# A change to a kernel

A Trainium2 kernel in Tile for eight cores. Each change is traced through the code before it is run; then its result is given, and at the end why.

## The inputs

From the reference program:

~~~python
D_MODEL = 1024
BATCH = 1
SEQ = 256
DEPTH = 2
N_MEM = 256
MLSTM_HEADS = 4
MLSTM_HEAD_DIM = D_MODEL // 16
MLSTM_WIDTH = MLSTM_HEADS * MLSTM_HEAD_DIM
MLSTM_CHUNK = 64
MLSTM_CONV = 4
CONF_CHANNELS = D_MODEL // 4
CONF_KERNEL = 31
FOX_HEADS = 8
FOX_HEAD_DIM = D_MODEL // 16
FOX_WIDTH = FOX_HEADS * FOX_HEAD_DIM
FOX_BLOCK = 128
MIX_WIDTH = MLSTM_WIDTH + CONF_CHANNELS + FOX_WIDTH
XATTN_HEADS = 4
XATTN_HEAD_DIM = D_MODEL // 8
XATTN_WIDTH = XATTN_HEADS * XATTN_HEAD_DIM
D_FF = ((8 * D_MODEL // 3) + 255) // 256 * 256
N_EXPERTS = 8
TOP_K = 2
EXPERT_FF = D_FF
N_DENSE_LAYERS = (DEPTH + 1) // 2
N_MOE_LAYERS = DEPTH // 2
EPS = 1e-6
IN_SPLITS = (2 * MLSTM_WIDTH, MLSTM_WIDTH, MLSTM_WIDTH, MLSTM_HEADS, MLSTM_HEADS,
             2 * CONF_CHANNELS, FOX_WIDTH, FOX_WIDTH, FOX_WIDTH, FOX_HEADS)
IN_WIDTH = sum(IN_SPLITS)
IN_SPLIT_IDX = tuple(int(i) for i in np.cumsum(IN_SPLITS)[:-1])
kernel_name = "hybrid_mlstm_conformer_fox_moe_block"
~~~

The reference program's inputs, by name, type and shape, before any split over the cores:

~~~text
x: bfloat16 [1, 256, 1024]
mem: bfloat16 [1, 256, 1024]
norm_mix_w: bfloat16 [2, 1024]
w_in: bfloat16 [2, 1024, 3088]
mlstm_conv_w: bfloat16 [2, 4, 512]
mlstm_conv_b: bfloat16 [2, 512]
mlstm_b_i: bfloat16 [2, 4]
mlstm_b_f: bfloat16 [2, 4]
mlstm_norm_w: bfloat16 [2, 256]
conf_conv_w: bfloat16 [2, 31, 256]
conf_conv_b: bfloat16 [2, 256]
conf_ln_w: bfloat16 [2, 256]
conf_ln_b: bfloat16 [2, 256]
fox_b_f: bfloat16 [2, 8]
w_out: bfloat16 [2, 1024, 1024]
norm_xattn_w: bfloat16 [2, 1024]
norm_mem_w: bfloat16 [2, 1024]
xattn_w_q: bfloat16 [2, 1024, 512]
xattn_w_kv: bfloat16 [2, 1024, 1024]
xattn_w_o: bfloat16 [2, 512, 1024]
norm_ffn_w: bfloat16 [2, 1024]
ffn_w_gate: bfloat16 [1, 1024, 2816]
ffn_w_up: bfloat16 [1, 1024, 2816]
ffn_w_down: bfloat16 [1, 2816, 1024]
router_w: bfloat16 [1, 1024, 8]
moe_w_gate: bfloat16 [1, 8, 1024, 2816]
moe_w_up: bfloat16 [1, 8, 1024, 2816]
moe_w_down: bfloat16 [1, 8, 2816, 1024]
norm_final_w: bfloat16 [1024]
~~~

## The kernel

This version passes the check below. Parts that the changes do not touch are left out, as marked.

~~~python
import concourse.bass as bass
from concourse import mybir
F32 = mybir.dt.float32
BF = mybir.dt.bfloat16
H = mybir.dt.float16
ALU = mybir.AluOpType
ACTF = mybir.ActivationFunctionType
AX = mybir.AxisListType
GROUPS = [list(range(8))]
ALL8 = ("core_a", "core_b", "hbm")
EPS = 1e-6
DEPTH = 5
def input_shard_spec():
    return {
        "ffn_w_gate": (None, None, ALL8),
        "ffn_w_up": (None, None, ALL8),
        "ffn_w_down": (None, ALL8, None),
        "moe_w_gate": (None, ALL8, None, None),
        "moe_w_up": (None, ALL8, None, None),
        "moe_w_down": (None, ALL8, None, None),
        "fox_b_f": (None, ALL8),
        "mlstm_b_f": (None, ("core_a", "core_b")),
        "mlstm_b_i": (None, ("core_a", "core_b")),
        "mlstm_norm_w": (None, ALL8),
        "conf_conv_w": (None, None, ALL8),
        "conf_conv_b": (None, ALL8),
    }
class ConfNorm:
    def __init__(self, kern, c):
        self.kern, self.c = kern, c
    def center(self):
        kern, c = self.kern, self.c
        mu = kern.ps([32, 32])
        for r in range(8):
            kern.mm(mu[:], kern.cmean[:], c[:, r], r == 0, r == 7)
        self.xc = kern.wt([32, 8, 32], F32, "xc")
        kern.nc.vector.tensor_tensor(out=self.xc[:], in0=c[:], in1=mu[:].unsqueeze(1).to_broadcast([32, 8, 32]), op=ALU.subtract)
    def square(self):
        kern = self.kern
        self.sqb = kern.wt([32, 8, 32], BF, "sqb")
        kern.nc.scalar.activation(self.sqb[:], self.xc[:], ACTF.Square)
    def weigh(self, l):
        kern, xc = self.kern, self.xc
        va = self.va = kern.ps([32, 32])
        for r in range(8):
            kern.mm(va[:], kern.cmean[:], self.sqb[:, r], r == 0, r == 7)
        kern.nc.vector.tensor_tensor(out=xc[:], in0=xc[:], in1=kern.ln[:, 0, l].unsqueeze(2).to_broadcast([32, 8, 32]), op=ALU.mult)
    def finish(self, l):
        kern, nc, xc = self.kern, self.kern.nc, self.xc
        rs = kern.wt([32, 32], F32, "lnrs")
        kern.rstd(rs[:], self.va[:])
        nc.vector.tensor_tensor(out=xc[:], in0=xc[:], in1=rs[:].unsqueeze(1).to_broadcast([32, 8, 32]), op=ALU.mult)
        nc.vector.tensor_tensor(out=xc[:], in0=xc[:], in1=kern.ln[:, 1, l].unsqueeze(2).to_broadcast([32, 8, 32]), op=ALU.add)
class Kernel:
    def __init__(self, tc, ins, outs):
        self.tc, self.nc, self.ins, self.out = tc, tc.nc, ins, outs[0]
        self.sw = 0
        self.pieces = []
    def ps(self, shape, dt=F32):
        return self.psum.tile(shape, dt, tag="ps", name="ps")
    TAGS = {"hall": "big0", "send": "big1", "rx": "big0", "hallk": "big1", "rv": "big0", "res": "big1",
            "sw_e0": "eb", "sw_e1": "ec", "sel": "Pf", "selg": "Pm", "sg": "pt", "hsplit": "E", "h32": "fq",
            "xc": "xw", "sqb": "rsq", "lne": "ec", "xP": "Pf", "xPT": "pt", "fin": "hg", "yb": "hg", "yT": "pay", "onesf": "eb", "zb": "ec"}
    def wt(self, shape, dt, name, bufs=None, pool=None):
        kw = {} if bufs is None else {"bufs": bufs}
        return (pool or self.work).tile(shape, dt, tag=self.TAGS.get(name, name), name=name, **kw)
    def mm(self, out, lhsT, rhs, start, stop):
        return self.nc.tensor.matmul(out, lhsT, rhs, start=start, stop=stop)
    def tp(self, out, in_, n):
        ident = self.identh if in_.dtype == H else self.identb
        return self.nc.tensor.transpose(out, in_, ident[0:n, 0:n])
    def warm(self, n):
        for _ in range(n):
            self.mm(self.idle[:], self.zero[:, 0:128], self.zero[:], True, True)
    def after(self, inst, other):
        if other is None:
            return inst
        self.tc.add_manual_dep(
            inst.ins, other.ins.name,
            mybir.DependencyInfo(mybir.DependencyClass.Sync, mybir.DependencyReason.DATA),
            reason="order")
        return inst
    def exchange(self, dst, src, pat, kind, sizes=None, warm=12):
        tc = self.tc
        with tc.collective(replica_groups=GROUPS, shared_outs=[dst], sems=1) as cc:
            (r,) = cc.sems
            inc = cc.remote_dma_broadcast_einops(dst, src, remote_sem=r, sizes=sizes, **{kind: pat})
            cc.wait_inc(r, inc, acquire=[dst])
        self.warm(warm)
    def sigmoid(self, e, x):
        act = self.nc.scalar.activation
        act(e, x, ACTF.Exp, scale=-1.0)
        act(e, e, ACTF.Ln, bias=1.0)
        return act(e, e, ACTF.Exp, scale=-1.0)
    def stream(self, dst, src):
        i = self.nc.sync.dma_start(out=dst, in_=src)
        if len(self.pieces) >= DEPTH:
            self.after(i, self.pieces[-DEPTH])
        self.pieces.append(i)
    def rstd(self, out, x, scale=1.0):
        self.nc.scalar.activation(out, x, ACTF.Ln, scale=scale, bias=self.epsc[0:x.shape[0]])
        self.last_act = self.nc.scalar.activation(out, out, ACTF.Exp, scale=-0.5)
        return self.last_act
    def table(self, name):
        with self.tc.issue_after(self.last_act.ins):
            self.nc.scalar.preload_act_table_set(name)
    def consts(self):
        nc, C = self.nc, self.const
        self.epsc = C.tile([128, 1], F32, name="epsc")
        nc.vector.memset(self.epsc[:], EPS)
        ones = self.const.tile([128, 128], F32, name="onesf")
        nc.vector.memset(ones[:], 1.0)
        self.onef = ones[0:1, 0:1]
        self.zero = C.tile([128, 256], BF, name="zero")
        nc.vector.memset(self.zero[:], 0.0)
        self.idle = self.psum.tile([128, 256], F32, tag="idle", name="idle", bufs=1)
        self.warm(18)
        def ident(nm, dt):
            t = C.tile([128, 128], dt, name=nm)
            setattr(self, nm, t)
            nc.gpsimd.affine_select(out=t[:], in_=ones[:], pattern=[[-1, 128]], base=0,
                                    channel_multiplier=1, compare_op=ALU.is_equal, fill=0.0)
        ident("identh", H)
        ident("identb", BF)
        self.onesb = C.tile([128, 128], BF, name="onesb")
        nc.vector.memset(self.onesb[:], 1.0)
        self.tri = C.tile([128, 256], BF, name="tri")
        nc.vector.memset(self.tri[:], 1.0)
        self.dmean = C.tile([128, 128], BF, name="dmean")
        nc.vector.memset(self.dmean[:], 1.0 / 1024)
        self.cmean = C.tile([32, 32], BF, name="cmean")
        nc.vector.memset(self.cmean[:], 1.0 / 256)
        self.glu = C.tile([128, 288], H, name="glu")
        nc.vector.memset(self.glu[:], 0.0)
        self.xb = C.tile([128, 260], H, name="xb")
        nc.vector.memset(self.xb[:], 0.0)
        self.vv = C.tile([128, 2, 129], H, name="vv")
        nc.vector.memset(self.vv[:, :, 128:129], 1.0)
        self.fqk = C.tile([128, 2, 256], H, name="fqk")
        nc.vector.memset(self.fqk[:], 0.0)
        nc.vector.memset(self.fqk[64:65, 0], 1.0)
        nc.vector.memset(self.fqk[96:97, 0], 1.0)
        def rest():
            nc.gpsimd.affine_select(out=self.tri[:, 0:128], in_=self.onesb[:], pattern=[[1, 128]], base=0,
                                    channel_multiplier=-1, compare_op=ALU.is_ge, fill=0.0)
            self.maskt = C.tile([128, 128], BF, name="maskt")
            nc.gpsimd.affine_select(out=self.maskt[:], in_=self.zero[:, 0:128], pattern=[[1, 128]], base=0,
                                    channel_multiplier=-1, compare_op=ALU.is_ge, fill=1.0e30)
            self.maskb = C.tile([128, 128], BF, name="maskb")
            nc.gpsimd.affine_select(out=self.maskb[:], in_=self.zero[:, 0:128], pattern=[[-1, 128]], base=0,
                                    channel_multiplier=1, compare_op=ALU.is_ge, fill=-1.0e30)
        return rest
    def late_consts(self):
        nc, C = self.nc, self.const
        self.tris = C.tile([128, 128], BF, name="tris")
        nc.gpsimd.tensor_sub(self.tris[:], self.tri[:, 0:128], self.identb[:])
        self.iota = C.tile([128, 128], F32, name="iota")
        nc.gpsimd.iota(self.iota[:], pattern=[[1, 128]], base=0, channel_multiplier=0,
                       allow_small_or_imprecise_dtypes=True)
    def first_params(self, rest):
        nc, C, ins = self.nc, self.const, self.ins
        r0 = self.wt([16, 128], BF, "rows0", pool=self.early)
        nc.scalar.dma_start(out=r0[0:16], in_=ins["norm_mix_w"][:, :].rearrange("l (k p) -> (l k) p", p=128))
        nwm = self.nwm = C.tile([128, 2, 32], BF, name="nwm")
        cb = self.cb = C.tile([1, 2, 32], BF, name="cb")
        nc.scalar.dma_start(out=nwm[:], in_=ins["mlstm_norm_w"][:, :].partition_broadcast(128))
        nc.scalar.dma_start(out=cb[:], in_=ins["conf_conv_b"][:, :].unsqueeze(0))
        r0m = self.wt([8, 128], BF, "rows0m", pool=self.early)
        r1 = self.wt([24, 128], BF, "rows1", pool=self.early)
        nc.vector.memset(r1[:], 0.0)
        q, pid = nc.gpsimd, self.pid_pool
        gb = self.gb = C.tile([128, 3, 2], BF, name="gb")
        mb = self.mb = C.tile([1, 2, 128], BF, name="mb")
        for j in range(2):
            c = bass.ds((pid // 2) * 64 + 256 * j, 64)
            q.dma_start(out=r1[16:24, 64 * j:64 * j + 64], in_=ins["mlstm_conv_w"][:, :, c].rearrange("l t c -> (l t) c"))
        for l in range(2):
            w = ins["conf_conv_w"][l].flatten()
            q.dma_start(out=r1[8 * l:7 + 8 * l], in_=w[0:896].rearrange("(g f) -> g f", f=128))
            q.dma_start(out=r1[7 + 8 * l:8 + 8 * l, 0:96], in_=w[896:992].unsqueeze(0))
        rest()
        for j, n in enumerate(("fox_b_f", "mlstm_b_i", "mlstm_b_f")):
            q.dma_start(out=gb[:, j], in_=ins[n][:, 0].partition_broadcast(128))
        for j in range(2):
            c = bass.ds((pid // 2) * 64 + 256 * j, 64)
            q.dma_start(out=mb[:, :, 64 * j:64 * j + 64], in_=ins["mlstm_conv_b"][:, c].unsqueeze(0))
        q.dma_start(out=r0m[:], in_=ins["norm_mem_w"][bass.ds(pid // 4, 1)].rearrange("o (k p) -> (o k) p", p=128))
        self.md, self.cd, self.nw = {}, {}, {}
        def norms():
            p = self.ps([128, 16], BF)
            self.tp(p[:], r0[0:16], 16)
            c0 = C.tile([128, 16], F32, name="cols0")
            nc.vector.tensor_copy(c0[:, 0:16], p[:])
            for l in range(2):
                self.nw["norm_mix_w", l] = c0[:, 8 * l:8 * l + 8]
        def mem_norm():
            p = self.ps([128, 8], BF)
            self.tp(p[:], r0m[:], 8)
            self.nmem = C.tile([128, 8], F32, name="colsm")
            nc.vector.tensor_copy(self.nmem[:], p[:])
        self.mem_norm_w = mem_norm
        def taps():
            p = self.ps([128, 24], BF)
            self.tp(p[:], r1[:], 24)
            c1 = C.tile([128, 24], F32, name="cols1")
            nc.vector.tensor_copy(c1[:], p[:])
            self.cw = c1[:, 0:16].rearrange("p (l g) -> p l g", l=2)
            self.mc = c1[:, 16:24].rearrange("p (l t) -> p l t", l=2)
            self.id4 = C.tile([128, 32], BF, name="id4")
            with nc.allow_low_precision("one nonzero term"):
                nc.vector.tensor_reduce(out=self.id4[:], in_=self.identb[:].rearrange("p (j c) -> p c j", j=4), axis=AX.X, op=ALU.add)
        return norms, taps
    def more_params(self):
        nc, C, ins = self.nc, self.const, self.ins
        q = nc.gpsimd
        r2 = self.wt([40, 128], BF, "rows2", pool=self.early)
        for r, nm in ((0, "norm_xattn_w"), (16, "norm_ffn_w")):
            q.dma_start(out=r2[r:r + 16], in_=ins[nm][:, :].rearrange("l (k p) -> (l k) p", p=128))
        q.dma_start(out=r2[32:40], in_=ins["norm_final_w"][:].rearrange("(k p) -> k p", p=128))
        r3 = self.wt([32, 32], BF, "rows3", pool=self.early)
        q.dma_start(out=r3[0:16], in_=ins["conf_ln_w"][:, :].rearrange("l (r c) -> (l r) c", c=32))
        q.dma_start(out=r3[16:32], in_=ins["conf_ln_b"][:, :].rearrange("l (r c) -> (l r) c", c=32))
        def finish():
            p = self.ps([128, 40], BF)
            self.tp(p[:], r2[:], 40)
            c2 = C.tile([128, 40], F32, name="cols2")
            nc.vector.tensor_copy(c2[:], p[:])
            for r, nm in ((0, "norm_xattn_w"), (16, "norm_ffn_w")):
                for l in range(2):
                    self.nw[nm, l] = c2[:, r + 8 * l:r + 8 * l + 8]
            self.nw["norm_final_w", 0] = c2[:, 32:40]
            p3 = self.ps([32, 32], BF)
            self.tp(p3[:], r3[:], 32)
            c3 = C.tile([32, 2, 2, 8], F32, name="cols3")
            nc.vector.tensor_copy(c3[:].rearrange("p a b c -> p (a b c)"), p3[:])
            self.ln = c3
        return finish
    def late_params(self):
        nc, C, ins = self.nc, self.const, self.ins
        self.router = C.tile([128, 8, 8], BF, name="router")
        nc.sync.dma_start(out=self.router[:], in_=ins["router_w"][0].rearrange("(k p) e -> p k e", p=128))
    def diag(self, l, eng):
        nc, C = self.nc, self.const
        md = self.md[l] = C.tile([128, 4, 128], BF, name=f"md{l}")
        eng.tensor_tensor(out=md[:], in0=self.identb[:].unsqueeze(1).to_broadcast([128, 4, 128]),
                          in1=self.mc[:, l].unsqueeze(2).to_broadcast([128, 4, 128]), op=ALU.mult)
        cd = self.cd[l] = C.tile([128, 8, 32], BF, name=f"cd{l}")
        nc.gpsimd.tensor_tensor(out=cd[:], in0=self.id4[:].unsqueeze(1).to_broadcast([128, 8, 32]),
                                in1=self.cw[:, l].unsqueeze(2).to_broadcast([128, 8, 32]), op=ALU.mult)
    def mixer_weights(self, l, hook=None):
        nc, T, pid = self.nc, self.trunk, self.pid_sp
        w = self.ins["w_in"]
        d = {n: T.tile([128, 8, c], BF, tag="w" + n, name="w" + n) for n, c in (("A", 128), ("B", 128), ("C", 64), ("D", 169))}
        h = pid // 2
        for n, c0, off, c in (("D", 160, pid + 3080, 1), ("D", 161, None, 8), ("D", 64, h * 64 + 512, 64),
                              ("D", 0, pid * 64 + 2568, 64), ("D", 128, pid * 32 + 768, 32),
                              ("C", 0, pid * 32 + 1032, 32), ("C", 32, pid * 32 + 1288, 32),
                              ("B", 0, h * 64, 64), ("B", 64, h * 64 + 256, 64),
                              ("A", 0, pid * 64 + 1544, 64), ("A", 64, pid * 64 + 2056, 64)):
            if n == "C" and c0 == 0 and hook:
                hook()
            cols = bass.ds(off, c) if off is not None else slice(1024, 1032)
            self.stream(d[n][:, :, c0:c0 + c], w[l, :, cols].rearrange("(k p) c -> p k c", p=128))
        return d
    def load_wout(self, l):
        w = self.trunk.tile([128, 8, 1024], BF, tag="wout", name="wout")
        src = self.ins["w_out"][l]
        for lo, n, base, step in ((0, 32, 256, 2), (32, 32, 0, 2), (64, 64, 512, 1)):
            v = src[base:base + 8 * n, :].rearrange("(r c) d -> c r d", c=n)
            for r in range(0, 8, step):
                self.stream(w[lo:lo + n, r:r + step], v[:, r:r + step])
        return w
    def load_xattn(self, l):
        wq = self.xpool.tile([128, 8, 512], BF, tag="wq", name="wq")
        wo = self.xpool.tile([128, 4, 1024], BF, tag="wo", name="wo")
        q = self.ins["xattn_w_q"][l].rearrange("(k p) c -> p k c", p=128)
        for k in range(8):
            self.stream(wq[:, k], q[:, k])
        o = self.ins["xattn_w_o"][l].rearrange("(k p) c -> p k c", p=128)
        for k in range(4):
            for j in (0, 512):
                self.stream(wo[:, k, j:j + 512], o[:, k, j:j + 512])
        return wq, wo
    def load_x(self):
        nc = self.nc
        self.xin = self.wt([128, 2, 1024], BF, "xin", pool=self.early)
        xv = self.ins["x"][0].rearrange("(t p) d -> p t d", p=128)
        for t in range(2):
            nc.sync.dma_start(out=self.xin[:, t], in_=xv[:, t])
    def token_ss(self, src, on_act):
        nc = self.nc
        ss = self.wt([128, 1], F32, "ss", bufs=4)
        junk = self.wt([128, 1024], BF, f"junk{on_act}", pool=self.early)
        if on_act:
            nc.scalar.activation(junk[:], src, ACTF.Square, accum_out=ss[:])
        else:
            nc.vector.tensor_tensor_reduce(out=junk[:], in0=src, in1=src, scale=1.0, scalar=0.0, op0=ALU.mult, op1=ALU.add, accum_out=ss[:])
        return ss
    def token_rms(self, ss):
        r = self.wt([128, 1], F32, "rs", bufs=4)
        self.rstd(r[:], ss[:], 1.0 / 1024)
        return r
    def norm_all_tokens(self, norms):
        nc = self.nc
        hall = self.wt([128, 8, 256], H, "hallk")
        self.warm(0)
        ss = [self.token_ss(self.xin[:, t], 1 - t) for t in range(2)]
        dg = []
# ... lines 309 to 315 left out
        for t in range(2):
            for kk in range(2):
                p = self.ps([128, 4, 128])
                for j in range(4):
                    k = kk * 4 + j
                    self.mm(p[:, j], self.xin[:, t, k * 128:(k + 1) * 128], dg[t][:], True, True)
                nd = 3 if kk else 2
                k0 = kk * 4
                nc.vector.tensor_tensor(out=hall[:, k0:k0 + nd, t * 128:(t + 1) * 128], in0=p[:, 0:nd],
                                        in1=w[:, k0:k0 + nd].unsqueeze(2).to_broadcast([128, nd, 128]), op=ALU.mult)
                for j in range(nd, 4):
                    nc.scalar.mul(hall[:, k0 + j, t * 128:(t + 1) * 128], p[:, j], w[:, k0 + j:k0 + j + 1])
        return hall
    def residual_init(self):
        nc = self.nc
        xm = self.wt([32, 1024], BF, "xmine", pool=self.early)
        nc.sync.dma_start(out=xm[:], in_=self.ins["x"][0, bass.ds(self.pid_sp * 32, 32), :])
        def finish():
            p = self.ps([128, 8, 32], BF)
            for k in range(8):
                self.tp(p[:, k], xm[:, k * 128:(k + 1) * 128], 32)
            x = self.wt([128, 8, 32], F32, "xT", bufs=2)
            nc.vector.tensor_copy(x[:], p[:])
            return x
        return finish
    def load_mem(self):
        nc = self.nc
        self.mem = self.wt([128, 2, 1024], BF, "mem", pool=self.early)
        nc.sync.dma_start(out=self.mem[:], in_=self.ins["mem"][0].rearrange("(t p) d -> p t d", p=128))
    def load_wkv(self):
        nc = self.nc
        self.wkv = self.wt([128, 8, 256], BF, "wkv", pool=self.early)
        l, h = self.pid_sp // 4, self.pid_sp % 4
        for j in range(2):
            nc.sync.dma_start(out=self.wkv[:, :, 128 * j:128 * j + 128],
                              in_=self.ins["xattn_w_kv"][bass.ds(l, 1), :, bass.ds(h * 128 + 512 * j, 128)]
                              .rearrange("o (k p) c -> p (o k) c", p=128))
    def memory_transpose(self):
        self.mT = self.wt([128, 8, 256], H, "mT", pool=self.early)
        self.mtp = []
        for t in range(2):
            p = self.ps([128, 8, 128], BF)
            for k in range(8):
                self.tp(p[:, k], self.mem[:, t, k * 128:(k + 1) * 128], 128)
            self.mtp.append(p)
    def memory_copy(self):
        nc = self.nc
        for t in range(2):
            for kk in range(2):
                o, i = self.mT[:, 4 * kk:4 * kk + 4, t * 128:(t + 1) * 128], self.mtp[t][:, 4 * kk:4 * kk + 4]
                if t and kk:
                    nc.vector.tensor_copy(o, i)
                else:
                    nc.scalar.copy(o, i)
    def memory_squares(self, c):
        if c == 0:
            self.msq = self.early.tile([128, 8, 256], BF, tag="xin", name="msq")
        k = slice(2 * c, 2 * c + 2)
        self.nc.gpsimd.tensor_tensor(out=self.msq[:, k], in0=self.mT[:, k], in1=self.mT[:, k], op=ALU.mult)
    def memory_weights(self, c):
        if c == 0:
            self.mem_norm_w()
            self.wk = self.early.tile([128, 8, 256], H, tag="mem", name="wk")
        k = slice(2 * c, 2 * c + 2)
        self.nc.gpsimd.tensor_tensor(out=self.wk[:, k], in0=self.wkv[:, k],
                                     in1=self.nmem[:, k].unsqueeze(2).to_broadcast([128, 2, 256]), op=ALU.mult)
    def memory_rstd(self):
        sp = self.ps([128, 2])
        for t in range(2):
            for k in range(8):
                self.mm(sp[:, t:t + 1], self.msq[:, k, t * 128:(t + 1) * 128], self.onesb[:, 0:1], k == 0, k == 7)
        self.mrs = self.wt([128, 2], F32, "mrs")
        self.rstd(self.mrs[:], sp[:], 1.0 / 1024)
    def memory_kv(self, t):
        nc = self.nc
        if t == 0:
            self.kv = self.wt([128, 512], H, "kvsend", pool=self.early)
            self.kt = self.wt([128, 2, 128], H, "ktok", pool=self.early)
        p = self.ps([128, 256])
        for k in range(8):
            self.mm(p[:], self.mT[:, k, t * 128:(t + 1) * 128], self.wk[:, k], k == 0, k == 7)
        rs = self.mrs[:, t:t + 1]
        nc.scalar.mul(self.kt[:, t], p[:, 0:128], rs)
        nc.vector.tensor_scalar(out=self.kv[:, 256 + 128 * t:384 + 128 * t], in0=p[:, 128:256], scalar1=rs, scalar2=None, op0=ALU.mult)
    def memory_kt(self):
        tpp = self.ps([128, 2, 128], H)
        for t in range(2):
            self.tp(tpp[:, t], self.kt[:, t], 128)
        self.nc.scalar.copy(self.kv[:, 0:256], tpp[:].rearrange("p a b -> p (a b)"))
    def gather_kv(self):
        self.kvall = self.const.tile([128, 8, 512], H, name="kvall")
        self.exchange(self.kvall[:], self.kv[:], "R p f -> S p R f", "repeat")
    def vmem(self, l, t, h):
        return self.kvall[:, 4 * l + h, 256 + t * 128:384 + t * 128]
    def mixer(self, l, hall, w, hook):
        nc = self.nc
        act = nc.scalar.activation
        def hr(k):
            return hall[:, k, :]
        def hl(k, t):
            return hall[:, k, t * 128:(t + 1) * 128]
        cat = self.wt([128, 256], H, "cat", bufs=2)
        hcat = self.wt([32, 256], H, "hcat", bufs=2)
        zd = self.ps([128, 2, 169])
        for t in range(2):
            for k in range(8):
                self.mm(zd[:, t], hl(k, t), w["D"][:, k], k == 0, k == 7)
        hook("zD")
        zc = self.ps([64, 256])
        for k in range(8):
            self.mm(zc[:], w["C"][:, k], hr(k), k == 0, k == 7)
        g = self.wt([128, 2, 3], F32, "g")
        gb = self.gb[:, :, l].unsqueeze(1)
        nc.vector.tensor_tensor(out=g[:, :, 1:3], in0=zd[:, :, bass.ds(self.pid_dve // 2 + 161, 2, 4)],
                                in1=gb[:, :, 1:3].to_broadcast([128, 2, 2]), op=ALU.add)
        nc.vector.tensor_tensor(out=g[:, :, 0:1], in0=zd[:, :, 160:161], in1=gb[:, :, 0:1].to_broadcast([128, 2, 1]), op=ALU.add)
        gf = g[:, :, 0:3:2]
        na = self.wt([128, 2, 2], F32, "na")
        nc.vector.scalar_tensor_tensor(out=na[:], in0=gf, scalar=-1.0, in1=gf, op0=ALU.mult, op1=ALU.min)
        act(na[:], na[:], ACTF.Exp)
        act(na[:], na[:], ACTF.Ln, bias=1.0)
        lf = self.wt([128, 2, 2], F32, "lf")
        nc.vector.scalar_tensor_tensor(out=lf[:], in0=gf, scalar=0.0, in1=na[:], op0=ALU.min, op1=ALU.subtract)
        lfs = self.wt([128, 2, 2, 2], BF, "lfs")
        nc.vector.tensor_copy(lfs[:, 0], lf[:])
        nc.vector.tensor_sub(lfs[:, 1], lf[:], lfs[:, 0])
        hook("gates")
        zb = self.ps([128, 256])
        for k in range(8):
            self.mm(zb[:], w["B"][:, k], hr(k), k == 0, k == 7)
        ec = self.wt([32, 256], F32, "ec")
        og = self.wt([128, 2, 32], F32, "og")
        act(ec[:], zc[32:64], ACTF.Exp, scale=-1.0)
        act(og[:], zd[:, :, 128:160], ACTF.Exp, scale=-1.0)
        act(ec[:], ec[:], ACTF.Ln, bias=1.0)
        xb = self.xb
        nc.scalar.copy(xb[:, 4:260], zb[:])
        act(ec[:], ec[:], ACTF.Exp, scale=-1.0)
        vv = self.vv
        nc.scalar.copy(vv[:, :, 0:128], zd[:, :, 0:128])
        bp = self.ps([128, 2])
        for t in range(2):
            seq = [(s, e) for s in range(t + 1) for e in range(2)]
            for i, (s, e) in enumerate(seq):
                self.mm(bp[:, t:t + 1], self.tri[:, 0:128] if s == t else self.onesb[:], lfs[:, e, s, 1:2], i == 0, i == len(seq) - 1)
        a = self.wt([128, 2], F32, "a")
        nc.vector.tensor_sub(a[:], g[:, :, 1], bp[:])
        as_ = self.wt([128, 2, 2], BF, "as_")
        nc.vector.tensor_copy(as_[:, 0], a[:])
        nc.vector.tensor_sub(as_[:, 1], a[:], as_[:, 0])
        za = self.ps([128, 256])
        for k in range(8):
            self.mm(za[:], w["A"][:, k], hr(k), k == 0, k == 7)
        hook("zA")
        ap_ = self.ps([128, 256])
        for t in range(2):
            for e in range(2):
                self.mm(ap_[:, t * 128:(t + 1) * 128], as_[:, e, t:t + 1].to_broadcast([128, 128]), self.identb[:], e == 0, e == 1)
        cb = self.ps([128, 256])
        for j in range(4):
            self.mm(cb[:], self.md[l][:, j], xb[:, 1 + j:257 + j], j == 0, False)
        self.mm(cb[:], self.mb[:, l], self.onesb[0:1, 0:1].to_broadcast([1, 256]), False, True)
        cp = self.ps([128, 256])
        for i, (s, e) in enumerate(((0, 0), (0, 1), (1, 0), (1, 1))):
            self.mm(cp[64:97, 128 * s:256], lfs[:, e, s, 0:1].to_broadcast([128, 33]), self.tri[:, 0:256 - 128 * s], i == 0, i == 3)
        glu = self.glu
        nc.vector.tensor_tensor(out=glu[0:32, 30:286], in0=zc[0:32], in1=ec[:], op=ALU.mult)
        for j in range(1, 4):
            nc.vector.tensor_copy(glu[32 * j:32 * j + 32, 30 - j:286 - j], glu[0:32, 30:286])
        fqk = self.fqk
        nc.scalar.mul(fqk[0:64, 0], za[0:64], 0.125)
        eb = self.wt([128, 256], F32, "eb")
        act(eb[:], cb[:], ACTF.Exp, scale=-1.0)
        nc.scalar.copy(fqk[0:64, 1], za[64:128])
        act(eb[:], eb[:], ACTF.Ln, bias=1.0)
        nc.scalar.mul(fqk[64:97, 1], cp[64:97], -1.0)
        act(eb[:], eb[:], ACTF.Exp, scale=-1.0)
        hc = self.ps([32, 256])
        for gidx in range(8):
            self.mm(hc[:], self.cd[l][:, gidx], glu[:, 4 * gidx:4 * gidx + 256], gidx == 0, False)
        self.mm(hc[:], self.cb[:, l], self.onesb[0:1, 0:1].to_broadcast([1, 256]), False, True)
        M = self.wt([128, 256], F32, "M")
        nc.vector.tensor_tensor_scan(out=M[:], data0=self.zero[:], data1=ap_[:], initial=0.0, op0=ALU.max, op1=ALU.max)
        Mm = self.wt([128, 2, 128], F32, "Mm")
        nc.vector.tensor_tensor(out=Mm[:], in0=M[:].rearrange("p (t s) -> p t s", t=2),
                                in1=self.maskt[:].unsqueeze(1).to_broadcast([128, 2, 128]), op=ALU.add)
        nc.vector.scalar_tensor_tensor(out=fqk[96:97, 1], in0=cp[96:97], scalar=-1.0, in1=fqk[96:97, 1], op0=ALU.mult, op1=ALU.subtract)
        E = self.wt([128, 384], F32, "E")
        act(E[:, 128:256], M[:, 128:256], ACTF.Exp, scale=-1.0, bias=a[:, 0:1])
        act(E[:, 0:128], Mm[:, 0], ACTF.Exp, scale=-1.0, bias=a[:, 0:1])
        act(E[:, 256:384], Mm[:, 1], ACTF.Exp, scale=-1.0, bias=a[:, 1:2])
        nc.scalar.copy(hcat[:], hc[:])
        hcr = self.wt([32, 8, 32], H, "hcr", bufs=2)
        self.exchange(hcr[:], hcat[:], "R p (S t) -> S p R t", "rearrange", warm=0)
        hook("hc")
        self.warm(4)
        mp = self.ps([128, 2])
        for t in range(2):
            self.mm(mp[:, t:t + 1], M[0:1, t * 128:(t + 1) * 128], self.onef[:], True, True)
        qk = self.wt([64, 2, 256], H, "qk")
        for j in range(2):
            nc.vector.tensor_tensor(out=qk[:, j], in0=cb[64 * j:64 * j + 64], in1=eb[64 * j:64 * j + 64], op=ALU.mult)
        L = self.ps([128, 384])
        for c0, t in ((0, 0), (128, 1)):
            n = 128 * (t + 1)
            self.mm(L[:, c0:c0 + n], fqk[0:97, 0, t * 128:(t + 1) * 128], fqk[0:97, 1, 0:n], True, False)
            self.mm(L[:, c0 + n - 128:c0 + n], self.identb[:], self.maskb[:], False, True)
        self.warm(2)
        S = self.ps([128, 384])
        self.mm(S[:, 0:256], qk[:, 1, 0:128], qk[:, 0, :], True, True)
# ... lines 526 to 537 left out
        nc.vector.tensor_add(em[:], em[:], mp[:])
        self.warm(5)
        num = self.ps([128, 2, 65])
        self.mm(num[:, 0], Pm[:, 0:128], vv[:, 0, 64:129], True, True)
# ... lines 542 to 558 left out
        act(sq[:], sq[:], ACTF.Exp, scale=-0.5)
        self.warm(5)
        hook("tail")
        norm = ConfNorm(self, hcr)
        ptp = self.ps([128, 384], H)
        for i in range(3):
            self.tp(ptp[:, i * 128:(i + 1) * 128], Pf[:, i * 128:(i + 1) * 128], 128)
        nc.vector.tensor_tensor(out=og[:], in0=og[:], in1=self.nwm[:, l].unsqueeze(1).to_broadcast([128, 2, 32]), op=ALU.mult)
        norm.center()
        pt = self.wt([128, 384], H, "pt")
# ... lines 569 to 571 left out
        for t in range(2):
            nc.vector.scalar_tensor_tensor(out=hmo[:, t], in0=num[:, t, mine], scalar=sq[:, t:t + 1], in1=og[:, t], op0=ALU.mult, op1=ALU.mult)
        self.warm(4)
        norm.square()
        of = self.ps([128, 256])
# ... lines 577 to 586 left out
        norm.finish(l)
        self.conf_silu(norm.xc, catr, hook)
        return catr
    def conf_silu(self, xc, out, hook):
        nc = self.nc
        e = self.wt([32, 8, 32], F32, "lne")
        act = nc.scalar.activation
        hook("sent")
        act(e[:], xc[:], ACTF.Exp, scale=-1.0)
        hook("sig1")
        act(e[:], e[:], ACTF.Ln, bias=1.0)
        hook("sig2")
        act(e[:], e[:], ACTF.Exp, scale=-1.0)
        nc.vector.tensor_tensor(out=out[0:32], in0=xc[:], in1=e[:], op=ALU.mult)
    def project_out(self, w, nk, rhs, x):
        nc = self.nc
        p = self.ps([128, 8, 32])
        first = None
        for dt in range(8):
            for k in range(nk):
                i = self.mm(p[:, dt], w[:, k, dt * 128:(dt + 1) * 128], rhs[:, k], k == 0, k == nk - 1)
                first = first or i
        y = self.wt([128, 8, 32], F32, "xT", bufs=2)
        nc.vector.tensor_add(y[:], x[:], p[:])
        return y, first
    def rms(self, x, w, out_dt=H, name="h"):
# ... lines 613 to 615 left out
        xw = self.wt([128, 8, 32], F32, "xw")
        nc.vector.tensor_tensor(out=xw[:], in0=x[:], in1=w.unsqueeze(2).to_broadcast([128, 8, 32]), op=ALU.mult)
        p = self.ps([128, 32])
        for k in range(8):
# ... lines 620 to 622 left out
        h = self.wt([128, 8, 32], out_dt, name)
        nc.vector.tensor_tensor(out=h[:], in0=xw[:], in1=r[:].unsqueeze(1).to_broadcast([128, 8, 32]), op=ALU.mult)
        return h
    def cross(self, l, x, wq, wo):
# ... lines 627 to 640 left out
        P = self.wt([128, 256], H, "xP")
# ... lines 642 to 647 left out
        PT = self.wt([128, 2, 128], H, "xPT")
# ... lines 649 to 656 left out
    def fold(self, rv, x):
        nc = self.nc
        p = self.ps([128, 256])
        for r in range(8):
            self.mm(p[:], self.identb[:], rv[:, r], r == 0, r == 7)
        y = self.wt([128, 8, 32], F32, "xT", bufs=2)
        nc.vector.tensor_add(y[:].rearrange("p a b -> p (a b)"), x[:].rearrange("p a b -> p (a b)"), p[:])
        return y
    def swish_mul(self, dst, gate, up, shape):
        nc = self.nc
        self.sw = 1 - self.sw
        e = self.wt(shape, F32, f"sw_e{self.sw}")
        self.last_act = nc.scalar.activation(e[:], gate, ACTF.Silu)
        return nc.vector.tensor_tensor(out=dst, in0=e[:], in1=up, op=ALU.mult)
    def ffn_dense(self, hall, wg, wu, wdn):
# ... lines 672 to 674 left out
        for m in range(3):
            M = 128 if m < 2 else 96
            p = self.ps([128, 2, 256])
            for j, w in enumerate((wg, wu)):
                for k in range(8):
                    i = self.mm(p[0:M, j], w[:, k, m * 128:m * 128 + M], hall[:, k], k == 0, k == 7)
# ... lines 681 to 683 left out
        for dp in range(4):
            p = self.ps([128, 2, 256])
            for j in range(2):
                dt = dp * 2 + j
                for m in range(3):
                    M = 128 if m < 2 else 96
# ... lines 690 to 692 left out
            if dp % 2:
                nc.scalar.copy(o, i)
            else:
                nc.vector.tensor_copy(o, i)
        return send, ev
    def route(self, h32, pay):
# ... lines 699 to 703 left out
        for e in range(2):
            for k in range(8):
                self.mm(lg[:], hh[:, e, k], self.router[:, k], e == 0 and k == 0, e == 1 and k == 7)
        tpp = self.ps([32, 1024], H)
        for k in range(8):
# ... lines 709 to 724 left out
    def moe(self, rx, wgu, wd, rv):
# ... lines 726 to 728 left out
        pid = self.pid_dve
        nc.vector.tensor_tensor(out=gsel[:].unsqueeze(2), in0=gall[:, :, 0, bass.ds(pid, 1)], in1=gall[:, :, 1, bass.ds(pid, 1)], op=ALU.add)
        mk = self.wt([128, 2], BF, "mk")
        nc.vector.tensor_scalar(out=mk[:], in0=gsel[:], scalar1=0.0, scalar2=None, op0=ALU.is_gt)
# ... lines 733 to 735 left out
        self.mm(pp[:, 0:1], self.tris[:], mk[:, 0:1], True, True)
        self.mm(pp[:, 1:2], self.onesb[:], mk[:, 0:1], True, False)
        self.mm(pp[:, 1:2], self.tris[:], mk[:, 1:2], False, True)
        self.mm(pp[:, 2:3], self.onesb[:], mk[:, 0:1], True, False)
        self.mm(pp[:, 2:3], self.onesb[:], mk[:, 1:2], False, True)
        pos = self.wt([128, 3], F32, "pos")
        nc.vector.tensor_copy(pos[:], pp[:])
# ... lines 743 to 746 left out
        C = 128
        def block(c0, add, mm):
            if c0:
                nc.vector.tensor_scalar(out=pos[:], in0=pos[:], scalar1=-float(c0), scalar2=None, op0=ALU.add)
            sel = self.wt([128, 2, C], H, "sel")
            selg = self.wt([128, 2, C], H, "selg")
# ... lines 753 to 781 left out
            def down(dt, m0, m1):
                for m in range(m0, m1):
                    mm(ps[dt // 2][:, dt % 2], wd[m // 11][:, m % 11, dt * 128:(dt + 1) * 128], aT[:, m], m == 0, m == 21)
            for d0 in (0, 4):
# ... lines 786 to 789 left out
                for d in (d0, d0 + 2):
                    down(d + 1, 0, 22)
                    if d == d0:
                        nc.scalar.copy(yT[:, d:d + 2], ps[d // 2][:])
                    else:
                        nc.vector.tensor_copy(yT[:, d:d + 2], ps[d // 2][:])
            yb = self.wt([128, 8, 128], H, "yb", pool=self.late)
            for q in range(4):
# ... lines 798 to 800 left out
                if q % 2:
                    nc.vector.tensor_copy(yb[:, 2 * q:2 * q + 2], yp[:])
                else:
                    nc.scalar.copy(yb[:, 2 * q:2 * q + 2], yp[:])
            for dp in range(4):
# ... lines 806 to 808 left out
                for j in range(2):
# ... lines 810 to 814 left out
                    elif j:
                        nc.scalar.copy(o, i)
                    else:
                        nc.vector.tensor_copy(o, i)
        eng = nc.tensor
# ... lines 820 to 823 left out
        def mm_n(out, lhsT, rhs, start, stop):
            if start:
                return self.mm(out, lhsT, rhs, start, stop)
            return self.mm(out.shape_from_register(reg), lhsT, rhs.shape_from_register(reg), start, stop)
# ... lines 828 to 835 left out
    def run(self):
        tc, nc, ins = self.tc, self.nc, self.ins
        with tc.sbuf_pool(name="const", bufs=1) as self.const, \
                tc.sbuf_pool(name="work", bufs=1) as self.work, \
                tc.sbuf_pool(name="wgu", bufs=1) as wgup, \
                tc.sbuf_pool(name="xattn", bufs=1, side="right") as self.xpool, \
                tc.psum_pool(name="psum", bufs=7) as self.psum:
            wgu = [wgup.tile([128, 2, 8, 256], BF, name=f"wgu{c}") for c in range(11)]
            def load_wgu(cs):
                for c in cs:
                    for j, nm in enumerate(("moe_w_gate", "moe_w_up")):
                        src = ins[nm][0, 0, :, c * 256:(c + 1) * 256].rearrange("(k p) f -> p k f", p=128)
                        for k in range(0, 8, 2):
                            self.stream(wgu[c][:, j, k:k + 2], src[:, k:k + 2])
            with tc.sbuf_pool(name="trunk", bufs=1, side="right") as self.trunk:
                with tc.sbuf_pool(name="early", bufs=1) as self.early:
                    nc.scalar.preload_act_table_set("natural_log_exp_and_others")
                    self.load_x()
                    self.pid_sp = nc.sync.partition_id()
                    self.pid_pool = nc.gpsimd.partition_id()
                    rest = self.consts()
                    norms, taps = self.first_params(rest)
                    finish2 = self.more_params()
                    self.pid_dve = nc.vector.partition_id()
                    state = {}
                    w0 = self.mixer_weights(0, self.load_mem)
                    self.load_wkv()
                    xinit = self.residual_init()
                    wout0 = self.load_wout(0)
                    wq0, wo0 = self.load_xattn(0)
                    self.late_params()
                    load_wgu(range(0, 4))
                    hall = self.norm_all_tokens(norms)
                    self.warm(8)
                    state = {}
                    def hook(i):
                        if i == "zD":
                            self.memory_transpose()
                            taps()
                        elif i == "gates":
                            self.memory_copy()
                            self.diag(0, nc.vector)
                            for c in range(4):
                                self.memory_squares(c)
                        elif i == "hc":
                            for c in range(4):
                                self.memory_weights(c)
                            self.memory_rstd()
                        elif i == "tail":
                            finish2()
                        elif i == "sent":
                            self.memory_kv(0)
                        elif i == "sig1":
                            self.memory_kv(1)
                            state["x"] = xinit()
                        elif i == "sig2":
                            self.memory_kt()
                            self.gather_kv()
                    catr = self.mixer(0, hall, w0, hook)
                    xT = state["x"]
                with tc.sbuf_pool(name="ffn", bufs=1) as fp:
                    fg = fp.tile([128, 8, 352], BF, name="fg")
                    fu = fp.tile([128, 8, 352], BF, name="fu")
                    fd = fp.tile([128, 3, 1024], BF, name="fd")
                    for t, nm in ((fg, "ffn_w_gate"), (fu, "ffn_w_up")):
                        src = ins[nm][0].rearrange("(k p) c -> p k c", p=128)
                        for k in range(0, 8, 2):
                            self.stream(t[:, k:k + 2], src[:, k:k + 2])
                    for m in range(3):
                        n = 128 if m < 2 else 96
                        for j in (0, 512):
                            self.stream(fd[0:n, m, j:j + 512], ins["ffn_w_down"][0, m * 128:m * 128 + n, j:j + 512])
                    w1 = self.mixer_weights(1)
                    wout1 = self.load_wout(1)
                    wq1, wo1 = self.load_xattn(1)
                    load_wgu(range(4, 11))
                    xT, ev = self.project_out(wout0, 8, catr, xT)
                    xT, ev = self.cross(0, xT, wq0, wo0)
                    h = self.rms(xT, self.nw["norm_ffn_w", 0])
                    self.table("silu_and_others")
                    hall = self.wt([128, 8, 8, 32], H, "hall")
                    self.exchange(hall[:], h[:], "R p k t -> S p k R t", "repeat")
                    self.late_consts()
                    self.diag(1, nc.gpsimd)
                    send, ev = self.ffn_dense(hall[:].rearrange("p k r t -> p k (r t)"), fg, fu, fd)
                    self.table("natural_log_exp_and_others")
                    rv = self.wt([128, 8, 256], H, "rv")
# ... lines 923 to 929 left out
            with tc.sbuf_pool(name="wdA", bufs=1) as wdp, \
                    tc.sbuf_pool(name="wdB", bufs=1, side="right") as wdq:
                self.late = wdp
                wd = [wdp.tile([128, 11, 1024], BF, name="wdA"), wdq.tile([128, 11, 1024], BF, name="wdB")]
# ... lines 934 to 943 left out
                rv = self.xpool.tile([128, 8, 256], H, tag="wq", name="rvm")
# ... lines 945 to 958 left out
def kernel(tc, ins, outs):
    E = mybir.EngineType
    with tc.manual_schedule(engines={E.PE, E.Activation, E.DVE, E.Pool}):
        Kernel(tc, ins, outs).run()
~~~

## The check

Each version is built for the chip and then run in the instruction-level simulator with its race detector on. The run must end, and the outputs must be finite and agree with the reference within bounds. A version can fail by a data race, a semaphore race, a deadlock, NaN or inf, wrong values, a read of memory that it has not written, or a refusal by the build. The simulator fills memory that was never written with NaN and refuses most reads of bytes that still belong to an earlier tile. Tile gives a tile its slot at its first write; tiles of one tag take their slots in the order in which the code first writes them, while other ready work may be reordered; a deadlock over slots is found when the kernel is built.

## Change 1, to the kernel above

~~~diff
--- before.py
+++ after.py
@@ -163,8 +163,6 @@
         nc.scalar.dma_start(out=r0[0:16], in_=ins["norm_mix_w"][:, :].rearrange("l (k p) -> (l k) p", p=128))
         nwm = self.nwm = C.tile([128, 2, 32], BF, name="nwm")
         cb = self.cb = C.tile([1, 2, 32], BF, name="cb")
-        nc.scalar.dma_start(out=nwm[:], in_=ins["mlstm_norm_w"][:, :].partition_broadcast(128))
-        nc.scalar.dma_start(out=cb[:], in_=ins["conf_conv_b"][:, :].unsqueeze(0))
         r0m = self.wt([8, 128], BF, "rows0m", pool=self.early)
         r1 = self.wt([24, 128], BF, "rows1", pool=self.early)
         nc.vector.memset(r1[:], 0.0)
@@ -180,10 +178,12 @@
             q.dma_start(out=r1[7 + 8 * l:8 + 8 * l, 0:96], in_=w[896:992].unsqueeze(0))
         rest()
         for j, n in enumerate(("fox_b_f", "mlstm_b_i", "mlstm_b_f")):
-            q.dma_start(out=gb[:, j], in_=ins[n][:, 0].partition_broadcast(128))
+            nc.scalar.dma_start(out=gb[:, j], in_=ins[n][:, 0].partition_broadcast(128))
         for j in range(2):
             c = bass.ds((pid // 2) * 64 + 256 * j, 64)
             q.dma_start(out=mb[:, :, 64 * j:64 * j + 64], in_=ins["mlstm_conv_b"][:, c].unsqueeze(0))
+        q.dma_start(out=cb[:], in_=ins["conf_conv_b"][:, :].unsqueeze(0))
+        q.dma_start(out=nwm[:], in_=ins["mlstm_norm_w"][:, :].partition_broadcast(128))
         q.dma_start(out=r0m[:], in_=ins["norm_mem_w"][bass.ds(pid // 4, 1)].rearrange("o (k p) -> (o k) p", p=128))
         self.md, self.cd, self.nw = {}, {}, {}
         def norms():
@@ -257,7 +257,7 @@
                               ("C", 0, pid * 32 + 1032, 32), ("C", 32, pid * 32 + 1288, 32),
                               ("B", 0, h * 64, 64), ("B", 64, h * 64 + 256, 64),
                               ("A", 0, pid * 64 + 1544, 64), ("A", 64, pid * 64 + 2056, 64)):
-            if n == "C" and c0 == 0 and hook:
+            if n == "B" and c0 == 0 and hook:
                 hook()
             cols = bass.ds(off, c) if off is not None else slice(1024, 1032)
             self.stream(d[n][:, :, c0:c0 + c], w[l, :, cols].rearrange("(k p) c -> p k c", p=128))
@@ -424,6 +424,7 @@
         zc = self.ps([64, 256])
         for k in range(8):
             self.mm(zc[:], w["C"][:, k], hr(k), k == 0, k == 7)
+        hook("zC")
         g = self.wt([128, 2, 3], F32, "g")
         gb = self.gb[:, :, l].unsqueeze(1)
         nc.vector.tensor_tensor(out=g[:, :, 1:3], in0=zd[:, :, bass.ds(self.pid_dve // 2 + 161, 2, 4)],
@@ -441,8 +442,13 @@
         nc.vector.tensor_sub(lfs[:, 1], lf[:], lfs[:, 0])
         hook("gates")
         zb = self.ps([128, 256])
-        for k in range(8):
-            self.mm(zb[:], w["B"][:, k], hr(k), k == 0, k == 7)
+        def project_b():
+            for k in range(8):
+                self.mm(zb[:], w["B"][:, k], hr(k), k == 0, k == 7)
+        if l:
+            project_b()
+        else:
+            self.warm(6)
         ec = self.wt([32, 256], F32, "ec")
         og = self.wt([128, 2, 32], F32, "og")
         act(ec[:], zc[32:64], ACTF.Exp, scale=-1.0)
@@ -458,14 +464,19 @@
             seq = [(s, e) for s in range(t + 1) for e in range(2)]
             for i, (s, e) in enumerate(seq):
                 self.mm(bp[:, t:t + 1], self.tri[:, 0:128] if s == t else self.onesb[:], lfs[:, e, s, 1:2], i == 0, i == len(seq) - 1)
+        if not l:
+            project_b()
         a = self.wt([128, 2], F32, "a")
         nc.vector.tensor_sub(a[:], g[:, :, 1], bp[:])
         as_ = self.wt([128, 2, 2], BF, "as_")
         nc.vector.tensor_copy(as_[:, 0], a[:])
         nc.vector.tensor_sub(as_[:, 1], a[:], as_[:, 0])
         za = self.ps([128, 256])
-        for k in range(8):
-            self.mm(za[:], w["A"][:, k], hr(k), k == 0, k == 7)
+        def project_a():
+            for k in range(8):
+                self.mm(za[:], w["A"][:, k], hr(k), k == 0, k == 7)
+        if l:
+            project_a()
         hook("zA")
         ap_ = self.ps([128, 256])
         for t in range(2):
@@ -475,6 +486,8 @@
         for j in range(4):
             self.mm(cb[:], self.md[l][:, j], xb[:, 1 + j:257 + j], j == 0, False)
         self.mm(cb[:], self.mb[:, l], self.onesb[0:1, 0:1].to_broadcast([1, 256]), False, True)
+        if not l:
+            project_a()
         cp = self.ps([128, 256])
         for i, (s, e) in enumerate(((0, 0), (0, 1), (1, 0), (1, 1))):
             self.mm(cp[64:97, 128 * s:256], lfs[:, e, s, 0:1].to_broadcast([128, 33]), self.tri[:, 0:256 - 128 * s], i == 0, i == 3)
@@ -869,20 +882,20 @@
                     self.warm(8)
                     state = {}
                     def hook(i):
-                        if i == "zD":
+                        if i == "zC":
+                            taps()
                             self.memory_transpose()
-                            taps()
                         elif i == "gates":
+                            self.diag(0, nc.vector)
                             self.memory_copy()
-                            self.diag(0, nc.vector)
                             for c in range(4):
                                 self.memory_squares(c)
                         elif i == "hc":
                             for c in range(4):
                                 self.memory_weights(c)
-                            self.memory_rstd()
                         elif i == "tail":
                             finish2()
+                            self.memory_rstd()
                         elif i == "sent":
                             self.memory_kv(0)
                         elif i == "sig1":
~~~

### Trace

1. The diff, in order.
 - `first_params`: the DMAs into `nwm` [128,2,32] and `cb` [1,2,32] leave the ACT queue for the Pool queue, after `mb`; the three into `gb` [128,3,2] go from Pool to ACT, after `rest()`.
 - `mixer_weights`: `hook()` (that is, `load_mem`) fires before the first "B" piece instead of the first "C" piece.
 - `mixer`: a new `hook("zC")` after the `zc` matmuls.
 - `mixer`: the `zb` matmuls become `project_b()`, called in place for l=1; for l=0, `self.warm(6)` stands there.
 - `mixer`: for l=0, `project_b()` is called after the `bp` loop.
 - `mixer`: the `za` matmuls become `project_a()`; for l=0 it is called after the `cb` group.
 - `run`: `taps` and `memory_transpose` swap and move to "zC"; `diag(0)` precedes `memory_copy`; `memory_rstd` moves from "hc" to "tail".

2. Parameter DMAs. The destinations are const tiles, each with its own name. `gb` on ACT is a plain partition broadcast, the same kind of transfer that `nwm` was there. The Trainium skill's page "DMA: Bandwidth & Descriptors" gives plain transfers to either ACT or Pool and ties only cast, accumulate and transpose to one of them. The shapes are unchanged. The first readers come much later in the code: `gb` in the `g` adds, `cb` in the last `hc` matmul, `nwm` in the `og` multiply. Each DMA is issued in `first_params`, before those lines, so the read-after-write is seen and given a semaphore. Nothing is left open.

3. `load_mem`. The tuple order is D, D, D, D, D, C, C, B, B, A, A. The condition `n == "B" and c0 == 0` holds once, at index 7. `load_mem` does not append to `self.pieces`, so the distance of 5 in `stream` is unaltered. `mem` is written before `memory_transpose`, which is reached only through `mixer`. Layer 1 passes no hook. Closed.

4. `hook("zC")`. At l=0 the list is now `if i == "zC": taps(); self.memory_transpose()`; "zD" matches no printed branch and does nothing. `taps` makes `mc`, `cw` and `id4`; `diag(0)` in "gates" reads them, and "zC" comes before "gates". `md[0]` and `cd[0]` are therefore built before the `cb` and `hc` matmuls. The layer-1 hook is in left-out lines of `run`, so what it does with "zC" is not seen.

5. PSUM slots of tag "ps" (7) at l=0, by first write: `zd`, `zc`, the `taps` tile, `mtp[0]`, `mtp[1]`, `bp`, `zb`, `ap_`, `cb`, `za`, `cp`, `hc`. Does a PE write ever need a slot whose release lies behind a later PE instruction? The `taps` tile is freed by a DVE copy before `diag`. `mtp` is freed by `memory_copy`, three copies on ACT and one on DVE, none needing later PE work. `zd` is freed by the `g` adds, the `og` exponential and the `vv` copy, and `bp` by `a`. By `hc` the holders are `zc`, `ap_`, `cb`, `za`, `cp` and `hc`, six, plus `zb` if its reader is late. The count by itself fits. It does assume that the reader of `zb` comes after its writer, which the next step examines.

6. `project_b` at l=0. The code after the change, in order, with the unprinted middle of the two hunks taken from the kernel text:
 - `zb = self.ps([128, 256])`
 - `else: self.warm(6)`, which writes `self.idle`, not `zb`
 - `act(ec[:], zc[32:64], ACTF.Exp, scale=-1.0)`, then the `og` exponential and the `ec` logarithm
 - `nc.scalar.copy(xb[:, 4:260], zb[:])`
 - `act(ec[:], ec[:], ACTF.Exp, scale=-1.0)` and the `vv` copy
 - the `bp` matmuls
 - `if not l: project_b()`
 The question is whether anything writes `zb` before that copy. `self.ps` only names a tile; it writes nothing. The only writer of `zb` is the loop inside `project_b`, and its first call at l=0 is after `bp`. Neither hunk moves the copy: the first ends at `act(ec[:], zc[32:64]...)`, the second begins in the `bp` loop, and the copy lies between them untouched.

7. Can the dependency tracking repair that order? Dependencies are taken from the access history as the instructions are traced. When the copy is traced, `zb` has no write, so no read-after-write edge can be made. When `project_b` is traced later it finds an earlier reader, which gives a write-after-read edge: the matmuls wait for the copy. The copy is thus ahead of the matmuls by construction, and under `manual_schedule` with PE and ACT listed no reordering is asked for. The read takes all 128 partitions by 256 fp32, 1 KiB per partition, of a tile with no contents. As a slot comes only with the first write, the copy even addresses a tile without a placed slot; whether the builder stops there or the simulator meets the read is not shown. If it runs, the bytes are unwritten or those of an earlier tile in that bank.

8. Downstream of that: `xb[:, 4:260]` feeds the four `self.md[l][:, j]` matmuls into `cb`, then `eb`, `qk` and `S`. The real `zb` product is never read at l=0, since no second copy exists. If the read were allowed, the values would still be wrong or NaN. At l=1 `project_b()` runs in place and precedes the copy.

9. `project_a` at l=0. Does the same thing happen to `za`? Its readers are `nc.scalar.mul(fqk[0:64, 0], za[0:64], 0.125)` and `nc.scalar.copy(fqk[0:64, 1], za[64:128])`, both after the `cp` and `glu` lines, while `project_a()` runs before `cp`. The write comes first. `hook("zA")` has no printed branch at l=0.

10. `diag` before `memory_copy`, and `memory_rstd` at "tail". `memory_squares` still follows `memory_copy` in "gates", so `mT` is written before `msq`. `msq` is read at "tail", after its Pool writes; `mrs` is first used in `memory_kv(0)` at "sent", later than "tail", as `norm.finish` and `conf_silu` follow. `sp` is [128,2] in one slot and is freed by the ACT `Ln` of `rstd`. `self.last_act` is changed earlier, but `table` is used only after `rms`, outside the mixer. Nothing fails here.

11. Weighing. One fault stands: at l=0 the ACT copy into `xb` reads `zb` before its only writer, on every schedule and on every core. Other forms, such as a stop in the build because the tile has no slot, or NaN further on, are consequences of the same line. The forecast is a failure as a read of memory that was never written.

Verdict before the run: it reads memory that it has not written, or goes out of bounds (chance of passing: 3 in 100).

### Result

The version read memory that it had not written, or went out of bounds.

~~~text
concourse.bass_interp.WorkerFailure: Worker process crashed during simulation: 1 (exit code 1), 2 (exit code 1), 3 (exit code 1), 4 (exit code 1), 5 (exit code 1), 6 (exit code 1), 7 (exit code 1), 8 (exit code 1)
Worker 1 raised RuntimeError: Attempt to read data for psum tensor ps_452 (id: 12) accessed memory that's potentially conflicting with
- ps_359 (line 60, id: 6)
(The other workers' errors are in this exception's `raised`, and on stderr.)
~~~

## Trying a fix

Steps 6 and 7 found this fault. ps_452 (id 12) is likely `zb`, read by the ACT copy before `project_b()`; ps_359 (line 60, id 6) is the tile whose bytes conflict. The repair must trace that copy after both calls of `project_b()`.

~~~diff
--- before.py
+++ after.py
@@ -456,5 +456,4 @@
         act(ec[:], ec[:], ACTF.Ln, bias=1.0)
         xb = self.xb
-        nc.scalar.copy(xb[:, 4:260], zb[:])
         act(ec[:], ec[:], ACTF.Exp, scale=-1.0)
         vv = self.vv
@@ -467,4 +466,5 @@
         if not l:
             project_b()
+        nc.scalar.copy(xb[:, 4:260], zb[:])
         a = self.wt([128, 2], F32, "a")
         nc.vector.tensor_sub(a[:], g[:, :, 1], bp[:])
~~~

The copy now follows the writer of `zb` in both layers and still precedes the `cb` matmuls that read `xb`. The ACT copy waits for no later PE work, so the seven slots should still turn over; in layer 1 `zb` merely stays live past `bp`. The remaining risks are the layer-1 hook in left-out lines and a second fault behind the first, such as slot pressure at "tail". Both look small. Chance of passing: 89 in 100.

The patched version passed the check.

The pass confirms that the misplaced copy was the fault and that no second one stood behind it; the patched version was not run on a chip. The patch cures the fault and keeps the whole change. It gives up, in layer 1 too, the copy's place ahead of the last `ec` exponential and the `vv` copy. The code also allows the copy to stay in place for layer 1 and move for layer 0 alone.

## Why change 1 failed

The rule that decides is that a tile's bytes are its own only from its first write, and that `self.ps` does not write. It comes from the check's stated terms; the order of the lines comes from the code. Before the change the `zb` matmuls stood ahead of the ACT block in both layers, so the copy always had a write to wait for.

A chip would be harmed: by the code's order the copy would fill `xb` with whatever the bank held, and the `md` convolution, `cb` and `qk` would be computed from it (not run).

The trace in hindsight. The forecast was right, and the runs bear out its cause. Steps 6 and 7 decided it, and they hold.

The result settles step 7's doubt. The build accepted a read traced before the tile's first write, and the simulator met the read. Of step 7's two cases, unwritten bytes or an earlier tile's, the message speaks for another tile's. NaN and wrong values, raised in steps 8 and 11, were not reached.

Step 5 counted slots on the assumption that `zb`'s reader follows its writer, said so, and step 6 overturned it. Its list of holders at `hc` also counts `zc` wrongly: the last reader of `zc` is the product into `glu`, which the `hc` matmuls read, so `zc` is done with before them. That error only makes the count too high. The patched version restores that assumption, and it built without a deadlock over slots. Step 4 left layer 1's hook open, as its lines are not printed; the pass of the patched version shows no fault there.

To carry over. When a tile's first write is moved later, even for one layer alone, list every reader of that tile between the old place and the new one, and check that each still follows the first write.
